# A change to a kernel

A Trainium2 kernel in raw Bass. Each change is traced through the code before it is run; then its result is given, and at the end why.

## The inputs

From the reference program:

~~~python
D_MODEL = 1024
BATCH = 1
SEQ = 256
DEPTH = 2
EPS = 1e-6
NEG_INF = -1e30
FORCE_SCORE = 1e9
HEAD_DIM = 64
ATT_SCALE = HEAD_DIM ** -0.5
NSA_HEADS = 8
NSA_KV_GROUPS = 2
NSA_HPG = NSA_HEADS // NSA_KV_GROUPS
CMP_LEN = 32
CMP_STRIDE = 16
CMP_HIDDEN = 2 * HEAD_DIM
SEL_LEN = 64
SEL_TOPN = 16
WINDOW = 512
NSA_QBLOCK = 64
SB_HEADS = 8
SB_QBLOCK = 128
NSA_Q_W = NSA_HEADS * HEAD_DIM
NSA_KV_W = NSA_KV_GROUPS * HEAD_DIM
NSA_GATE_W = 3 * NSA_HEADS
SB_W = SB_HEADS * HEAD_DIM
ATT_SPLIT_W = [NSA_Q_W] + [NSA_KV_W] * 6 + [NSA_GATE_W] + [SB_W] * 3
ATT_IN_W = sum(ATT_SPLIT_W)
ATT_OUT_W = NSA_Q_W + SB_W
HGRN_EXPAND = 128
HGRN_HEADS = D_MODEL // HGRN_EXPAND
HGRN_DK = HGRN_EXPAND
HGRN_W = HGRN_HEADS * HGRN_DK
HGRN_DV = D_MODEL // HGRN_HEADS
HGRN_CHUNK = 64
REC_IN_W = 2 * HGRN_W + 2 * HGRN_HEADS * HGRN_DV
MOE_GROUPS = 4
MOE_EPG = 8
MOE_EXPERTS = MOE_GROUPS * MOE_EPG
MOE_TOPK = 2
MOE_FF = 256
N_ATT = (DEPTH + 1) // 2
N_REC = DEPTH // 2
~~~

The reference program's inputs, by name, type and shape:

~~~text
x: float32 [1, 256, 1024]
norm_mix: float32 [2, 1024]
norm_ffn: float32 [2, 1024]
att_w_in: float32 [1, 1024, 2840]
att_w_out: float32 [1, 1024, 1024]
cmp_pe_k: float32 [1, 32, 64]
cmp_w1_k: float32 [1, 2048, 128]
cmp_w2_k: float32 [1, 128, 64]
cmp_pe_v: float32 [1, 32, 64]
cmp_w1_v: float32 [1, 2048, 128]
cmp_w2_v: float32 [1, 128, 64]
rec_w_in: float32 [1, 1024, 4096]
rec_lb_logits: float32 [2, 1024]
rec_gnorm: float32 [1, 128]
rec_w_out: float32 [1, 1024, 1024]
moe_w_grp: float32 [2, 1024, 4]
moe_b_grp: float32 [2, 4]
moe_w_exp: float32 [2, 1024, 32]
moe_b_exp: float32 [2, 32]
moe_w_gate: float32 [2, 32, 1024, 256]
moe_w_up: float32 [2, 32, 1024, 256]
moe_w_down: float32 [2, 32, 256, 1024]
final_norm: float32 [1024]
~~~

## The kernel

This version passes the check below. Parts that the changes do not touch are left out, as marked.

~~~python
from contextlib import ExitStack
import concourse.bass as bass
from concourse import mybir
F32 = mybir.dt.float32
F32R = mybir.dt.float32r
I32 = mybir.dt.int32
ALU = mybir.AluOpType
ACT = mybir.ActivationFunctionType
AX = mybir.AxisListType
P = 128
T = 256
TT = T // P
D = 1024
KD = D // P
# ... lines 15 to 17 left out
DH = 64
# ... lines 19 to 41 left out
U_Q, U_KV, U_WG, U_CMP, U_QB, U_KB, U_VB, U_WO = range(8)
ATT_UNITS = 9
REC_UNITS = 10
BASE_REC = ATT_UNITS
# ... lines 46 to 67 left out
HIGH_BEFORE = {"q": 0, "kv": 4, "wg": 8, "att": 9, "mix0": 21, "rec": 29, "mix1": 61}
LOW_POOL = {"att": 0, "mix0": 12, "rec": 20, "mix1": 36}
LOW_DVE = {"q": 0, "kv": 4, "wg": 8, "rec": 9}
assert HIGH_BEFORE["mix1"] == 9 + ATT_QUARTERS + MIX_QUARTERS + REC_QUARTERS
READY = {"ident": 1, "eps": 2, "kv2_zero": 3, "later": 4, "rec": 5, "rec_zero": 7}
class Chain:
    def __init__(self, eng, semaphore, base=0):
        self.eng, self.semaphore, self.base, self.n = eng, semaphore, base, 0
    def __call__(self, ins):
        self.n += 1
        ins.then_inc(self.semaphore, 1)
        self.eng.wait_ge(self.semaphore, self.base + self.n)
class Arena:
    def __init__(self, tensor):
        self.tensor, self.at = tensor, 0
    def __call__(self, *shape):
        n = 1
        for s in shape:
            n *= s
        ap = self.tensor[:, self.at:self.at + n]
        self.at += n
        assert self.at <= self.tensor.shape[1], self.at
        if len(shape) == 2:
            return ap.rearrange("p (a b) -> p a b", a=shape[0])
        if len(shape) == 3:
            return ap.rearrange("p (a b c) -> p a b c", a=shape[0], b=shape[1])
        if len(shape) == 4:
            return ap.rearrange("p (a b c d) -> p a b c d", a=shape[0], b=shape[1], c=shape[2])
        return ap
def spread(ap, axis, n):
    a = ap.unsqueeze(axis)
    shape = list(a.shape)
    shape[axis] = n
    return a.broadcast_to(shape)
def hybrid_trunk(nc, x, norm_mix, norm_ffn, att_w_in, att_w_out, cmp_pe_k, cmp_w1_k, cmp_w2_k, cmp_pe_v,
                 cmp_w1_v, cmp_w2_v, rec_w_in, rec_lb_logits, rec_gnorm, rec_w_out, moe_w_grp, moe_b_grp,
                 moe_w_exp, moe_b_exp, moe_w_gate, moe_w_up, moe_w_down, final_norm, out):
    ctx = ExitStack()
    with ctx:
        address = {}
        def sb(name, shape, dt=F32):
            address[name] = (nc.sbuf_base + 31) // 32 * 32
            return ctx.enter_context(nc.sbuf_tensor(name, shape, dt))
        class Signals(dict):
            def __missing__(self, name):
# ... lines 113 to 119 stand in the diff
        xT = sb("xT", [P, KD, T])
        xg_parts = xg[:, :, :].rearrange("p t (k j) -> p t k j", k=KD)
        gain = sb("gain", [P, D])
        ident = sb("ident", [P, P])
        ones = sb("ones", [P, P])
        earlier = sb("earlier", [P, P])
        iota_slot = sb("iota_slot", [P, CAP])
        rank = sb("rank", [P, NE])
        iota_i = sb("iota_i", [P, NE], I32)
        norm_sum = sb("norm_sum", [P, 2 * NL + 1, TT])
        norm_part = sb("norm_part", [P, 2, TT, 4])
        norm_rstd = sb("norm_rstd", [P, 2 * NL + 1, TT])
        eps_col = sb("eps_col", [P, 1])
        w_route = sb("w_route", [P, KD, GR + NE])
        b_route = sb("b_route", [P, GR + NE])
        logit = sb("logit", [P, TT, GR + NE])
        route_t = sb("route_t", [P, 4, TT, NE])
        route_s = sb("route_s", [P, 16, TT])
        chosen = sb("chosen", [P, 2, TT, NE])
        member = sb("member", [P, TT, NE])
        slot_of = sb("slot_of", [P, TT, NE])
        share = sb("share", [P, TT, NE])
        weight = sb("weight", [P, 2, TT])
        passes_f = sb("passes_f", [P, PASS_MAX])
        passes = [sb(f"passes{l}", [1, 1], I32) for l in range(NL)]
        lb_rows = sb("lb_rows", [P, P])[:, :]
        gnorm = sb("gnorm", [P, RV])[:, :]
        arena_t = sb("arena", [P, 19600])
        psum = ctx.enter_context(nc.psum_tensor("psum", [P, 8, 512], F32))
        def bank(b):
            return psum[:, b, :]
        spare = arena_t[:, 0:SPARE * UW].rearrange("p (s w) -> p s w", s=SPARE)
        tail = SPARE * UW
        a = Arena(arena_t)
        qT = a(4, T)
        kv2 = a(2, NSA_G + 1, T)
        ksw = a(2, T)
        vsw = a(TT, 280)
        scores_at = a.at
        scores = a(2, HPG, T)
        probsT = a(2, TT, 512)
        cp = a(TT, NSA_H, 32)
        pcT = a(NSA_G, T)
# ... lines 163 to 236 left out
        mix_hi = rounded("mix_hi", [P, 8, T], "arena", 4 * tail)
        mix_lo = rounded("mix_lo", [P, 8, T], "xT")
# ... lines 239 to 245 left out
        def half_parts(base, m):
            return w_hi[:, m % 2], w_lo[:, RING_SLOT[base + m // 2], :, m % 2 * 256:(m % 2 + 1) * 256]
        def split_low(eng, base, r, stage):
            eng.wait_ge(s["w_high"], HIGH_BEFORE[stage] + r + 1)
            on_dve = stage == "kv" or stage == "rec" and r % 2 == 0
            eng.tensor_tensor(quarter_lo(base, r), quarter(base, r), quarter_hi(r).bitcast(F32), ALU.subtract)\
                .then_inc(s["w_low_dve" if on_dve else "w_low_pool"], 1)
# ... lines 253 to 269 left out
        def load(sp, dst, parts, arrived):
            for i, (part, src) in enumerate(parts):
                sp.dma_start(part(dst), src).then_inc(arrived if i < 2 else s["cmp_w1_rest"], 16)
# ... lines 273 to 278 left out
        def down_slots(l, last=False):
# ... lines 280 to 301 left out
        def load_down(sp, l, q, last=False):
# ... lines 303 to 308 left out
        def _(sp):
# ... lines 310 to 334 left out
            for l in range(NL):
                if l:
                    for i, parts in enumerate(plan_rec):
                        if i < 2:
                            sp.wait_ge(s["gate_up0"], NQ * more + NQ - 1)
                        elif i < FIRST_REC:
                            sp.wait_ge(s["down0"], NQ * more + NQ)
                        load_ring(sp, BASE_REC + i, parts)
                first = list(first_units(l))
                def load_first(c):
                    sp.wait_ge(s["unit_used"], FIRST_NEEDED[l][c])
                    load(sp, gate_up_slots(l, 0)[c], first[c], s[f"first_loaded{c}"])
# ... lines 347 to 396 left out
        def _(pool):
# ... lines 398 to 424 left out
            for dst, fill in ((cmask, NEG), (cvis, 0.0)):
                link(pool.affine_select(out=dst[:, :, :], in_=dst[:, :, :], compare_op=ALU.is_ge, fill=fill,
# ... lines 427 to 438 left out
            link(pool.tensor_scalar(iota_slot[:, :], rank[:, 0:CAP], 1.0, None, ALU.add))
# ... lines 440 to 449 left out
            for r in range(MIX_QUARTERS):
                split_low(pool, U_WO, r, "mix0")
# ... lines 452 to 487 left out
            pool.wait_ge(s["w_low_pool"], LOW_POOL["mix1"])
# ... lines 489 to 506 left out
        def _(act):
            link = Chain(act, s["act_chain"])
            def norm(v, t, buf):
# ... lines 510 to 512 left out
                else:
                    act.wait_ge(s["h_done"], H_NEEDED[v][t])
# ... lines 515 to 525 left out
            def split_mix(l, r):
                if r == 0:
                    act.wait_ge(*((s["rec_psum"], REC_QUARTERS) if l else (s["proj_psum"], 12)))
                if r >= 4:
                    act.wait_ge(s["mix_psum"], 8 * l + r // 2 * 2 - 2)
                split_high(BASE_REC + 8 if l else U_WO, r)
            def mix_and_norm(l):
                v = 2 * l + 1
                for m in range(4):
                    for r in (2 * m + 4, 2 * m + 5):
                        if r < MIX_QUARTERS:
                            split_mix(l, r)
                    for t in range(TT):
                        act.wait_ge(s["h_done"], 12 * l + 2 * m + t + 1)
# ... lines 540 to 566 left out
            def proj(n):
# ... lines 568 to 572 left out
                elif n == 2:
                    last = None
                    for kv in range(2):
                        for g in range(NSA_G):
                            part = bank(0)[g * DH:(g + 1) * DH, kv * T:(kv + 1) * T]
                            act.activation(kv2[0:DH, kv, g, :], part, ACT.Copy).then_inc(s["kv2_done"], 1)
                            last = act.activation(kv2[DH:P, kv, g, 0:T - 1], part[:, 1:T], ACT.Copy)
# ... lines 580 to 582 left out
                elif n == 4:
                    act.activation(vsw[:, 0, :], src[:, 0:280], ACT.Copy).then_inc(s["proj_even"], 1)
                elif n == 6:
                    act.activation(qbT[:, 0:2, :], src.rearrange("p (a t) -> p a t", a=2), ACT.Copy,
                                   scale=DH ** -0.5).then_inc(s["proj_even"], 1)
                elif n == 8:
                    act.activation(kbT[:, 0:2, :], src.rearrange("p (a t) -> p a t", a=2), ACT.Copy)\
                        .then_inc(s["proj_even"], 1)
                elif n == 10:
# ... lines 592 to 616 left out
            act.activation(vc4, bank(5)[:, 64:192].rearrange("p (g d) -> p g d", g=2), ACT.Copy)\
                .then_inc(s["cmp_kv_done"], 1)
            act.wait_ge(s["proj_even"], 3)
            act.wait_ge(s["proj_odd"], 3)
            act.activation(gates, vsw[:, :, C_GATE - C_KW:280], ACT.Exp, scale=-1.0)\
                .then_inc(s["gate_exp"], 1)
            for r in range(4):
                if r % 2 == 0:
                    act.wait_ge(s["proj_psum"], 3 + r // 2)
                split_high(U_QB, r)
            act.wait_ge(s["cmp_shifted"], 1)
            act.activation(cs, cs, ACT.Exp).then_inc(s["cmp_probs"], 1)
            def exps(u):
                nk = P * (u // 4 + 1)
                act.wait_ge(s["nsa_max"], u + 1)
                for i in range(HPG):
                    v = scores[:, u % 2, i, 0:nk]
                    act.activation(v, v, ACT.Exp, bias=stat[:, u % 2, 0, i:i + 1],
                                   accum_out=stat[:, u % 2, 1, i:i + 1]).then_inc(s["nsa_exp"], 1)
            def exp_ln(hd):
                act.wait_ge(s["sb_abs"], hd + 1)
                v = ztmp[:, hd % 2, :]
                link(act.activation(v, v, ACT.Exp))
                act.activation(v, v, ACT.Ln, bias=1.0).then_inc(s["sb_ln"], 1)
            exps(0)
            for u in range(8):
                if u + 1 < 8:
                    exps(u + 1)
                else:
                    exp_ln(0)
                n = PROJ_AT.get(u)
                if n in (6, 8, 10):
                    proj(n)
                if n in (6, 7, 8, 9):
                    act.wait_ge(s["proj_psum"], n + 1)
                    for r in (2 * n - 8, 2 * n - 7):
                        split_high(U_QB, r)
                if u == 0:
                    act.wait_ge(s["cmp_pT"], 1)
                    act.activation(pcT, bank(3).rearrange("p (g t) -> p g t", g=2), ACT.Copy)\
                        .then_inc(s["cmp_pT_done"], 1)
                act.wait_ge(s["nsa_pT"], u + 1)
# ... lines 659 to 664 stand in the diff
                               ACT.Copy).then_inc(s["oT_high"], 1)
            exp_ln(1)
# ... lines 667 to 674 stand in the diff
                act.activation(za[:, hd % 3, :], bank(SB_BANKS[hd])[:, 0:384], ACT.Exp).then_inc(s["sb_a"], 1)
            def route(l):
                act.wait_ge(s["route_diff"], l + 1)
                for t in range(TT):
                    act.activation(route_t[:, 3, t, 0:GR], logit[:, t, 0:GR], ACT.Exp,
                                   bias=route_s[:, 0, t:t + 1], accum_out=route_s[:, 1, t:t + 1])\
                        .then_inc(s["route_exp"], 1)
                act.activation(route_s[:, 5, :], route_s[:, 4, :], ACT.Exp).then_inc(s["route_exp"], 1)
            def gathered(l, n):
                act.wait_ge(s[f"gathered{l}"], 2 * n + 1)
                act.activation(gatheredT[:, 0:4, :], bank(0).rearrange("p (k c) -> p k c", k=4), ACT.Copy)\
                    .then_inc(s[f"gatheredT{l}"], 1)
            def silu(l, n):
                act.wait_ge(s[f"gate_up{l}"], n + 1)
                act.activation(egate, bank(3)[:, 0:FF], ACT.Exp, scale=-1.0).then_inc(s[f"egate{l}"], 1)
                act.wait_ge(s[f"egate{l}"], 3 * n + 1)
                act.activation(egate, egate, ACT.Ln, bias=1.0).then_inc(s[f"egate{l}"], 1)
                act.wait_ge(s[f"egate{l}"], 3 * n + 2)
                act.activation(egate, egate, ACT.Exp, scale=-1.0).then_inc(s[f"egate{l}"], 1)
            def turned(l, n):
                act.wait_ge(s[f"hid_psum{l}"], n + 1)
                act.activation(hidT, bank(4)[:, 0:FF].rearrange("p (j c) -> p j c", j=KF), ACT.Copy)\
                    .then_inc(s[f"hidT{l}"], 1)
                act.activation(shareT, bank(4)[:, FF:2 * FF].rearrange("p (t c) -> p t c", t=TT), ACT.Copy)\
                    .then_inc(s[f"shareT{l}"], 1)
            def rows(l, n):
                act.wait_ge(s[f"down{l}"], n + 1)
                act.activation(y_rows[:, 0:512], bank(5), ACT.Copy).then_inc(s[f"y_rows{l}"], 1)
            def body(l, n):
                gathered(l, n)
                turned(l, n - 1)
                silu(l, n)
                rows(l, n - 1)
            def experts(l):
                route(l)
                gathered(l, 0)
                silu(l, 0)
                body(l, 1)
                with act.Fori(1, NQ // 2) as i:
                    body(l, 2 * i)
                    body(l, 2 * i + 1)
                turned(l, NQ - 1)
# ... lines 717 to 730 left out
            def split_rec(r):
                if r == 0:
                    act.wait_ge(s["down0"], NQ * more + NQ)
                elif r >= 4:
# ... lines 735 to 753 left out
            def decay_exps(hh, first):
                sl = slice(4 * hh, 4 * hh + 4)
                if first:
# ... lines 757 to 804 left out
            for r in range(4):
                split_mix(1, r)
# ... lines 807 to 819 left out
            for b in range(4):
                act.wait_ge(s["recT_psum"], b + 1)
                act.activation(mix_hi[:, 4 * (b % 2):4 * (b % 2) + 4, (b // 2) * P:(b // 2 + 1) * P],
# ... lines 823 to 828 left out
        def _(dve):
            link = Chain(dve, s["dve_chain"])
            def norm(v, t):
# ... lines 832 to 836 left out
                rows, dst, g = h[:, t, :], xg[:, t, :], gain[:, :]
                if v < 2 * NL:
                    rows = rows.rearrange("p (j k) -> p j k", k=KD)
                    dst = xg_parts[:, t].rearrange("p k j -> p j k")
                    g = g.rearrange("p (j k) -> p j k", k=KD)
                dve.scalar_tensor_tensor(out=dst, in0=rows, scalar=norm_rstd[:, v, t:t + 1],
# ... lines 843 to 867 left out
            def proj(n):
                dve.wait_ge(s["proj_psum"], n + 1)
                src = bank(n % 2)
                pair = src.rearrange("p (a t) -> p a t", a=2)
                if n in (1, 7):
                    dst = (qT if n == 1 else qbT)[:, 2:4, :]
                    ins = dve.tensor_scalar(dst, pair, DH ** -0.5, None, ALU.mult)
                elif n == 3:
                    ins = dve.tensor_copy(ksw, pair)
                elif n == 5:
                    ins = dve.tensor_copy(vsw[:, 1, :], src[:, 0:280])
                elif n == 9:
                    ins = dve.tensor_copy(kbT[:, 2:4, :], pair)
# ... lines 881 to 897 left out
            for kv in range(2):
                link(dve.tensor_scalar(cmp_x[:, kv, :], hidden[:, kv, 0:NSA_G * NC],
                                       cmp_bias[:, kv:kv + 1], None, ALU.add))
            link(dve.tensor_tensor(cmp_g, cmp_x, cmp_x, ALU.mult))
            link(dve.tensor_scalar(cmp_g, cmp_g, GELU_B, 1.0, ALU.mult, ALU.add))
            dve.tensor_tensor(cmp_g, cmp_g, cmp_x, ALU.mult).then_inc(s["cmp_inner"], 1)
            dve.wait_ge(s["cmp_exp"], 1)
            link(dve.tensor_scalar(cmp_g, cmp_g, 1.0, None, ALU.add))
# ... lines 906 to 914 left out
            link(dve.tensor_scalar(gates, gates, 1.0, None, ALU.add))
            link(dve.reciprocal(gates, gates))
            dve.wait_ge(s["cmp_scores"], 1)
            for t in range(TT):
                for g in range(NSA_G):
                    c = t * HPG * NC
                    link(dve.tensor_tensor(cs[:, t, g * HPG:(g + 1) * HPG], bank(4 + g)[:, c:c + HPG * NC]
                                           .rearrange("p (h c) -> p h c", h=HPG),
                                           spread(cmask[:, t, :], 1, HPG), ALU.add))
# ... lines 924 to 927 left out
            def mask(u):
# ... lines 929 to 936 left out
                dve.tensor_tensor(v.rearrange("p (g j) k -> p g j k", g=NSA_G), src, m, ALU.add)\
# ... lines 938 to 952 left out
            def sb_abs(hd):
                dve.wait_ge(s["sb_z"], hd + 1)
                if hd >= 3:
                    dve.wait_ge(s["sb_e"], hd - 2)
                z, r = bank(SB_BANKS[hd])[:, 0:384], zt[:, hd % 3, :]
                link(dve.tensor_scalar(r, z, 0.0, None, ALU.max))
                dve.scalar_tensor_tensor(out=ztmp[:, hd % 2, :], in0=r, scalar=-2.0, in1=z,
                                         op0=ALU.mult, op1=ALU.add).then_inc(s["sb_abs"], 1)
            mask(0)
            dve.wait_ge(s["cmp_probs"], 1)
            link(dve.tensor_reduce(cstat[:, 1, :], flat, AX.X, ALU.add))
# ... lines 964 to 966 left out
                                   gates[:, :, 0:NSA_H], ALU.mult))
            link(dve.tensor_tensor(flat, flat, spread(cstat[:, 3, :], 2, NC), ALU.mult))
            for t in range(TT):
                dve.tensor_tensor(cp[:, t, :, 0:NC], cs[:, t], spread(cvis[:, t, :], 1, NSA_H), ALU.mult)\
                    .then_inc(s["cmp_p_done"], 1)
            for u in range(8):
                if u + 1 < 8:
                    mask(u + 1)
                scale(u)
                if PROJ_AT.get(u) in (7, 9, 11):
                    proj(PROJ_AT[u])
                if u == 7:
                    sb_abs(0)
                    sb_abs(1)
                if u >= 4:
                    dve.wait_ge(s["nsa_pT"], u + 1)
                    if u >= 6:
                        dve.wait_ge(s["nsa_pv"], u - 1)
                    dve.tensor_copy(probsT[:, u % 2, 1, :], bank(3)).then_inc(s["nsa_pT_odd"], 1)
            def out_low(a, b):
                dve.tensor_tensor(mix_lo[:, a:a + 2, :], bank(b).rearrange("p (a t) -> p a t", a=2),
                                  mix_hi[:, a:a + 2, :].bitcast(F32), ALU.subtract).then_inc(s["oT_low"], 1)
            def sb_out(b):
                dve.wait_ge(s["sb_pv"], 4 * b + 4)
                link(dve.tensor_copy(mix_hi[:, 4 + 2 * b:6 + 2 * b, :], bank(2 + b).rearrange("p (a t) -> p a t", a=2)))
                out_low(4 + 2 * b, 2 + b)
            for hd in range(SB_H):
                dve.wait_ge(s["sb_ln"], hd + 1)
                dve.tensor_tensor(zt[:, hd % 3, :], zt[:, hd % 3, :], ztmp[:, hd % 2, :], ALU.add)\
                    .then_inc(s["sb_t"], 1)
                if hd == 0:
                    for g in range(NSA_G):
                        dve.wait_ge(s["oT_high"], g + 1)
                        dve.wait_ge(s["proj_psum"], 12)
                        out_low(2 * g, 6 + g)
                if hd + 2 < SB_H:
                    sb_abs(hd + 2)
                if hd == 6:
                    sb_out(0)
            sb_out(1)
            def add_mix(l, banks):
                v = 2 * l + 1
# ... lines 1009 to 1017 stand in the diff
                for t in range(TT):
                    xT_half(v, t)
            def route(l):
                dve.wait_ge(s["route_psum"], l + 1)
                dve.wait_ge(s["route_loaded"], 64 * (l + 1))
                for t in range(TT):
                    ins = dve.tensor_tensor(logit[:, t, :], bank(4 + t)[:, 0:GR + NE], b_route[:, :], ALU.add)
                    ins.then_inc(s["route_logit"], 1)
                dve.wait_ge(s["route_logit"], TT * (l + 1))
                lg, le = logit[:, :, 0:GR], logit[:, :, GR:]
                t0, t1 = route_t[:, 0], route_t[:, 1]
                link(dve.tensor_reduce(route_s[:, 0, :], lg, AX.X, ALU.max, negate=True))
                link(dve.tensor_tensor(t0[:, :, 0:GR], lg, spread(route_s[:, 0, :], 2, GR), ALU.add))
                link(dve.scalar_tensor_tensor(out=t0[:, :, 0:GR], in0=t0[:, :, 0:GR], scalar=0.0,
                                              in1=spread(rank[:, 0:GR], 1, TT), op0=ALU.is_lt, op1=ALU.add))
                link(dve.tensor_reduce(route_s[:, 2, :], t0[:, :, 0:GR], AX.X, ALU.min))
                link(dve.tensor_tensor(t1[:, :, 0:GR], spread(rank[:, 0:GR], 1, TT),
                                       spread(route_s[:, 2, :], 2, GR), ALU.not_equal))
                for t in range(TT):
                    link(dve.scalar_tensor_tensor(out=t0[:, t, :].rearrange("p (g e) -> p g e", g=GR),
                                                  in0=spread(t1[:, t, 0:GR], 2, EPG), scalar=NEG,
                                                  in1=le[:, t, :].rearrange("p (g e) -> p g e", g=GR),
                                                  op0=ALU.mult, op1=ALU.add))
                for k in range(2):
                    link(dve.tensor_reduce(route_s[:, 6 + k, :], t0, AX.X, ALU.max))
                    link(dve.tensor_tensor(t1, t0, spread(route_s[:, 6 + k, :], 2, NE), ALU.is_lt))
                    link(dve.tensor_tensor(t1, t1, spread(rank[:, :], 1, TT), ALU.add))
                    link(dve.tensor_reduce(route_s[:, 3, :], t1, AX.X, ALU.min))
                    link(dve.tensor_tensor(chosen[:, k], spread(rank[:, :], 1, TT),
                                           spread(route_s[:, 3, :], 2, NE), ALU.is_equal))
                    if k == 0:
                        link(dve.scalar_tensor_tensor(out=t0, in0=chosen[:, 0], scalar=3.0 * NEG, in1=t0,
                                                      op0=ALU.mult, op1=ALU.add))
                dve.tensor_tensor(route_s[:, 4, :], route_s[:, 7, :], route_s[:, 6, :], ALU.subtract)\
                    .then_inc(s["route_diff"], 1)
                dve.tensor_tensor(member[:, :, :], chosen[:, 0], chosen[:, 1], ALU.add)\
                    .then_inc(s["member_done"], 1)
                dve.wait_ge(s["route_exp"], 3 * (l + 1))
                link(dve.tensor_scalar(route_s[:, 10, :], route_s[:, 5, :], 1.0, None, ALU.add))
                link(dve.tensor_tensor(route_s[:, 11, :], route_s[:, 10, :], route_s[:, 1, :], ALU.mult))
                link(dve.reciprocal(weight[:, 0, :], route_s[:, 11, :]))
                link(dve.tensor_tensor(weight[:, 1, :], weight[:, 0, :], route_s[:, 5, :], ALU.mult))
                dve.wait_ge(s["slot_psum"], l + 1)
                dve.wait_ge(s["member_done"], l + 1)
                link(dve.scalar_tensor_tensor(out=slot_of[:, :, :],
                                              in0=bank(6)[:, 0:TT * NE].rearrange("p (t e) -> p t e", t=TT),
                                              scalar=1.0, in1=member[:, :, :], op0=ALU.add, op1=ALU.mult))
            def shares_and_rounds(l):
                link(dve.tensor_tensor(route_t[:, 1], chosen[:, 0], spread(weight[:, 0, :], 2, NE), ALU.mult))
                link(dve.tensor_tensor(share[:, :, :], chosen[:, 1], spread(weight[:, 1, :], 2, NE), ALU.mult))
                link(dve.tensor_tensor(share[:, :, :], share[:, :, :], route_t[:, 1], ALU.add))
# ... lines 1069 to 1073 left out
                link(dve.tensor_reduce(route_s[:, 9, 0:1], passes_f[:, 0:PASS_MAX - 1], AX.X, ALU.add))
# ... lines 1075 to 1079 left out
            def add_rows(l, m, done):
                dve.wait_ge(s[f"added{l}"], 4 * m + 4)
                for i, b in enumerate(COMBINE_BANKS):
# ... lines 1083 to 1085 left out
                    dve.tensor_tensor(v, bank(b), v, ALU.add).then_inc(done, 1)
# ... lines 1087 to 1111 left out
            def experts(l):
# ... lines 1113 to 1132 left out
                with dve.If(more > 0):
                    with dve.Fori(0, more) as r:
                        dve.tensor_scalar(slot_of[:, :, :], slot_of[:, :, :], -float(CAP), None, ALU.add)\
# ... lines 1136 to 1144 left out
                add_rows(l, NQ * more + NQ - 1, s["h_done"])
# ... lines 1146 to 1162 left out
            link(dve.tensor_tensor(lbt[:, 2, :], lbt[:, 0, :], lbt[:, 1, :], ALU.add))
            link(dve.reciprocal(lbt[:, 3, :], lbt[:, 2, :]))
            link(dve.tensor_tensor(lbt[:, 0, :], lbt[:, 0, :], lbt[:, 3, :], ALU.mult))
            def key(m):
                v = rA[:, 2 * m:2 * m + 2, :]
                dve.wait_ge(s["rec_f"], m + 1)
                link(dve.tensor_scalar(v, v, 1.0, None, ALU.add))
# ... lines 1170 to 1172 left out
            def cumulate(hh):
# ... lines 1174 to 1176 left out
                dve.tensor_tensor_scan(flat_cum, reset, rC[:, sl, :].rearrange("p h t -> p (h t)"), 0.0,
                                       ALU.mult, ALU.add).then_inc(s["rec_cum"], 1)
# ... lines 1179 to 1200 left out
            for m in range(16):
# ... lines 1202 to 1205 left out
                elif m < 8:
# ... lines 1207 to 1220 left out
            for c in range(NCH - 1):
# ... lines 1222 to 1225 left out
                else:
                    for hd in range(RH):
                        d = slice(hd * RV, (hd + 1) * RV)
                        dve.scalar_tensor_tensor(out=states[c][:, d], in0=states[c - 1][:, d],
                                                 scalar=decay[:, hd, c:c + 1], in1=kv[:, d],
                                                 op0=ALU.mult, op1=ALU.add).then_inc(s["state_done"], 1)
# ... lines 1232 to 1242 left out
            for b in range(4):
                dve.wait_ge(s["recT_high"], b + 1)
                part = (slice(None), slice(4 * (b % 2), 4 * (b % 2) + 4), slice(b // 2 * P, (b // 2 + 1) * P))
                dve.tensor_tensor(mix_lo[part], bank(b).rearrange("p (k t) -> p k t", k=4),
                                  mix_hi[part].bitcast(F32), ALU.subtract).then_inc(s["recT_low"], 1)
# ... lines 1248 to 1250 left out
        def _(pe):
# ... lines 1252 to 1272 left out
            def tile_T(dst, lhs):
                for k in range(KD):
                    last = pe.matmul(dst, lhs(k), xT[:, k, :], start=(k == 0), stop=(k == KD - 1))
                return last
            def tile_rows(dst, t, rhs):
                for k in range(KD):
                    last = pe.matmul(dst, xT[:, k, t * P:(t + 1) * P], rhs(k), start=(k == 0), stop=(k == KD - 1))
                return last
            def three(dst, ready, a_hi, a_lo, b_hi, b_lo, a_first):
                for k in range(KD):
                    pe.matmul(dst, a_hi(k), b_hi(k), start=(k == 0), stop=False)
                    if a_first:
                        pe.matmul(dst, a_hi(k), b_lo(k), start=False, stop=False)
                    else:
                        pe.matmul(dst, a_lo(k), b_hi(k), start=False, stop=False)
                if ready is not None:
                    pe.wait_ge(*ready)
                for k in range(KD):
                    if a_first:
                        last = pe.matmul(dst, a_lo(k), b_hi(k), start=False, stop=(k == KD - 1))
                    else:
                        last = pe.matmul(dst, a_hi(k), b_lo(k), start=False, stop=(k == KD - 1))
                return last
            def proj(n):
# ... lines 1297 to 1307 left out
                elif n in (4, 5):
# ... lines 1309 to 1312 left out
                elif n in (6, 7, 8, 9):
                    for i in range(2):
                        r = 2 * (n - 6) + i
                        pe.wait_ge(s["w_low_pool"], LOW_POOL["att"] + r + 1)
# ... lines 1317 to 1319 left out
                else:
                    pe.wait_ge(s["w_low_pool"], LOW_POOL["att"] + 2 * (n - 6) + 2)
                    high, low = half_parts(U_QB, n - 6)
                    for t in range(TT):
                        last = three(b[:, t * 256:(t + 1) * 256], None, lambda k: x_hi[:, k, t * P:(t + 1) * P],
                                     lambda k: x_lo[:, t, k, :], lambda k: high[:, k, :],
                                     lambda k: low[:, k, :], True)
                last.then_inc(s["proj_psum"], 1)
            def free_units(k):
                pe.drain().then_inc(s["unit_used"], k)
# ... lines 1330 to 1332 left out
            free_units(1)
# ... lines 1334 to 1339 left out
            free_units(1)
# ... lines 1341 to 1361 left out
            free_units(2)
# ... lines 1363 to 1371 left out
                        last = pe.matmul(bank(4 + g)[:, c:c + NC], q_of(g * HPG + i, t), kcT[g * DH:(g + 1) * DH, :],
                                         start=True, stop=True)
            last.then_inc(s["cmp_scores"], 1)
            def nsa_scores(u):
                t, br, half, nk = u // 4, u // 2 % 2, u % 2, P * (u // 4 + 1)
                if u == 0:
                    pe.wait_ge(s["cmp_shifted"], 1)
                    pe.wait_ge(s["proj_odd"], 2)
                else:
                    pe.wait_ge(s["nsa_masked"], u)
                for j in range(2):
                    for g in range(NSA_G):
                        last = pe.matmul(bank(4 + g)[:, j * nk:(j + 1) * nk], q_of(g * HPG + 2 * half + j, t),
                                         ksw[g * DH:(g + 1) * DH, br, 0:nk], start=True, stop=True)
                last.then_inc(s["nsa_scores"], 1)
            def nsa_T(u):
                pe.wait_ge(s["nsa_scaled"], u + 1)
                if u >= 1:
                    pe.wait_ge(s["nsa_pT_even"], u)
                if u >= 5:
                    pe.wait_ge(s["nsa_pT_odd"], u - 4)
                for kb in range(u // 4 + 1):
                    for i in range(HPG):
                        last = pe.transpose(bank(2 + kb)[:, i * P:(i + 1) * P],
                                            scores[:, u % 2, i, kb * P:(kb + 1) * P], ident[:, :])
                last.then_inc(s["nsa_pT"], 1)
            def nsa_pv(u):
                t, br, half = u // 4, u // 2 % 2, u % 2
                pe.wait_ge(s["nsa_pT_even"], u + 1)
                if u >= 4:
                    pe.wait_ge(s["nsa_pT_odd"], u - 3)
                for kb in range(t + 1):
                    for g in range(NSA_G):
                        acc = bank(6 + g).rearrange("p (a t) -> p a t", a=2)
                        for par in range(2):
                            i = 2 * g + par
                            last = pe.matmul(acc[par * DH:(par + 1) * DH, half, t * P:(t + 1) * P],
                                             vsw[:, kb, br * P + g * DH:br * P + (g + 1) * DH],
                                             probsT[:, u % 2, kb, i * P:(i + 1) * P],
                                             start=False, stop=True, skip_group_check=True)
                last.then_inc(s["nsa_pv"], 1)
            def sb_z(pair):
                if pair == 0:
# ... lines 1415 to 1424 stand in the diff
                              start=True, stop=True, skip_group_check=True)
                for hd in (2 * pair, 2 * pair + 1):
                    p0 = hd % 2 * DH
                    pe.matmul(bank(SB_BANKS[hd])[:, T:T + P], kbT[p0:p0 + DH, pair, P:T], qbT[p0:p0 + DH, pair, P:T],
                              start=False, stop=True, skip_group_check=True).then_inc(s["sb_z_raw"], 1)
                for hd in (2 * pair, 2 * pair + 1):
                    pe.wait_ge(s["sb_z_raw"], hd + 1)
                    pe.matmul(bank(SB_BANKS[hd]).rearrange("p (a n) -> p a n", a=2)[:, :, 0:P], ident_r[:, :],
                              spread(before_r[:, :], 1, 2), start=False, stop=True, skip_group_check=True)\
                        .then_inc(s["sb_z"], 1)
            def sb_e(hd):
                pe.wait_ge(s["sb_t"], hd + 1)
                z, t = bank(SB_BANKS[hd]), zt[:, hd % 3, :]
                pe.matmul(z[:, 0:T], later_own, t[:, 0:T], start=False, stop=True, skip_group_check=True)
                pe.matmul(z[:, P:T], later_all, t[:, T:T + P], start=False, stop=True, skip_group_check=True)
                pe.matmul(z[:, T:T + P], later_own, t[:, T:T + P], start=False, stop=True, skip_group_check=True)\
                    .then_inc(s["sb_e"], 1)
            def sb_pv(pair):
                pe.wait_ge(s["sb_a"], 2 * pair + 2)
                acc = bank(2 + pair // 2)[:, pair % 2 * T:(pair % 2 + 1) * T]
                for kb in range(2):
                    for hd in (2 * pair, 2 * pair + 1):
                        p0, p = hd % 2 * DH, za[:, hd % 3, :]
                        out_t, of = (acc[p0:p0 + DH, P:T], p[:, T:T + P]) if kb else (acc[p0:p0 + DH, :], p[:, 0:T])
                        last = pe.matmul(out_t, vb[:, kb, hd * DH:(hd + 1) * DH], of, start=(kb == 0 and pair % 2 == 0),
                                         stop=True, skip_group_check=True)
                last.then_inc(s["sb_pv"], 2)
            nsa_scores(0)
            for u in range(8):
                if u + 1 < 8:
                    nsa_scores(u + 1)
                if u == 1:
                    pe.wait_ge(s["cmp_pT_done"], 1)
                    for i in range(HPG):
                        for g in range(NSA_G):
                            last = pe.matmul(bank(6 + g)[i % 2 * DH:(i % 2 + 1) * DH, i // 2 * T:(i // 2 + 1) * T],
                                             vc4[i * 32:(i + 1) * 32, g, :], pcT[i * 32:(i + 1) * 32, g, :],
                                             start=(i < 2), stop=True, skip_group_check=True)
                        if i % 2:
                            last.then_inc(s["cmp_pv"], 1)
                            pe.wait_ge(s["cmp_pv"], i // 2 + 1)
                if u >= 1:
                    nsa_pv(u - 1)
                if u in PROJ_AT:
                    proj(PROJ_AT[u])
                    if PROJ_AT[u] in (7, 9, 11):
                        free_units(1)
                if u == 0:
                    pe.wait_ge(s["cmp_p_done"], 2)
                    for g in range(NSA_G):
                        for t in range(TT):
                            last = pe.transpose(bank(3)[:, g * T + t * P:g * T + (t + 1) * P],
                                                cp[:, t, g * HPG:(g + 1) * HPG, :].rearrange("p h c -> p (h c)"),
                                                ident[:, :])
                    last.then_inc(s["cmp_pT"], 1)
                if u == 7:
                    sb_z(0)
# ... lines 1482 to 1511 stand in the diff
                              lambda j: high[:, j, :], lambda j: low[:, j, :], True).then_inc(s["mix_psum"], 1)
                    if m % 2:
# ... lines 1514 to 1521 stand in the diff
                pe.wait_ge(s["route_loaded"], 64 * (l + 1))
                for t in range(TT):
                    pe.wait_ge(s["xT_front"], TT * (2 * l + 1) + t + 1)
                    pe.wait_ge(s["xT_back"], TT * (2 * l + 1) + t + 1)
                    last = tile_rows(bank(4 + t)[:, 0:GR + NE], t, lambda k: w_route[:, k, :])
                last.then_inc(s["route_psum"], 1)
                keep_clock(ROUTE, 3)
                pe.wait_ge(s["member_done"], l + 1)
                both = member[:, :, :].rearrange("p t e -> p (t e)")
                pe.matmul(bank(6)[:, 0:2 * NE], earlier[:, :], both, start=True, stop=True, skip_group_check=True)
                pe.matmul(bank(6)[:, NE:2 * NE], ones[:, :], member[:, 0, :], start=False, stop=True,
                          skip_group_check=True).then_inc(s["slot_psum"], 1)
                pe.matmul(bank(7)[:, 0:NE], ones[:, :], member[:, 0, :], start=True, stop=False)
                pe.matmul(bank(7)[:, 0:NE], ones[:, :], member[:, 1, :], start=False, stop=True)\
                    .then_inc(s["total_psum"], 1)
            def combine(l, m, gathers=None):
                pe.wait_ge(s[f"shareT{l}"], m + 1)
                pe.wait_ge(s[f"y_rows{l}"], 2 * m + 2)
                for i, b in enumerate(COMBINE_BANKS):
                    t, half = divmod(i, 2)
                    if i == 2 and gathers is not None:
                        pe.wait_ge(s[f"gatheredT{l}"], 2 * gathers + 2)
                    pe.matmul(bank(b), shareT[:, t, :], y_rows[:, half * 512:(half + 1) * 512],
                              start=True, stop=True).then_inc(s[f"combined{l}"], 1)
            def gather(l, n):
                pe.wait_ge(s[f"slots{l}"], n + 1)
                for k in range(KD):
                    for t in range(TT):
                        last = pe.matmul(bank(k // 4)[:, k % 4 * P:(k % 4 + 1) * P], xg_parts[:, t, k, :],
                                         slots[:, t].rearrange("p e c -> p (e c)"), start=(t == 0), stop=(t == TT - 1))
                    if k % 4 == 3:
                        last.then_inc(s[f"gathered{l}"], 1)
            def gate_up(l, n, e, k, w):
                return pe.matmul(bank(3)[e * CAP:(e + 1) * CAP, :].rearrange("p (w f) -> p w f", w=2),
                                 gatheredT[:, k, e * CAP:(e + 1) * CAP], w, start=(k == 0), stop=(k == KD - 1))
            def first_gate_up(l):
                pe.wait_ge(s[f"gatheredT{l}"], 2)
                for c in range(KD // 2):
                    pe.wait_ge(s[f"first_loaded{c}"], 32 * (l + 1))
                    w = gate_up_slots(l, 0)[c].rearrange("p (w e r f) -> p w e r f", w=2, e=QE, r=2)
                    for r in range(2):
                        for e in range(QE):
# ... lines 1564 to 1651 left out
            for m in range(8):
# ... lines 1653 to 1655 left out
                for i in range(2):
                    r = 2 * m + i
                    if i:
                        pe.wait_ge(s["w_low_pool"], LOW_POOL["rec"] + m + 1)
# ... lines 1660 to 1664 left out
                if m % 2:
                    free_units(1)
            for m in range(8, 16):
# ... lines 1668 to 1672 left out
                pe.wait_ge(s["w_low_pool"], LOW_POOL["rec"] + m + 1)
                high, low = half_parts(BASE_REC, m)
                for t in range(TT):
                    three(bank(4 + m % 4)[:, t * 256:(t + 1) * 256], None,
                          lambda k: x_hi[:, k, t * P:(t + 1) * P], lambda k: x_lo[:, t, k, :],
                          lambda k: high[:, k, :], lambda k: low[:, k, :], True).then_inc(s["rec_psum"], 1)
                if m % 2:
                    free_units(1)
# ... lines 1681 to 1714 left out
            for t in range(TT):
                pe.wait_ge(s["rec_a_masked"], 4)
                acc = psum[:, 4 + 2 * t:6 + 2 * t, :].rearrange("p b n -> p (b n)")
                for hd in range(RH):
                    d = slice(hd * P, (hd + 1) * P)
                    pe.matmul(acc[:, d], aMv[:, t * RH + hd, :], rv[:, t, d], start=(hd % 4 == 0), stop=True,
                              skip_group_check=True)
                for c in (2 * t, 2 * t + 1):
                    if c == 0:
                        continue
                    pe.wait_ge(s["state_done"], RH * c)
                    for hd in range(RH):
                        d = slice(hd * P, (hd + 1) * P)
                        last = pe.matmul(acc[c % 2 * CH:(c % 2 + 1) * CH, d], r3[:, hd, c * CH:(c + 1) * CH],
                                         states[c - 1][:, d], start=False, stop=True, skip_group_check=True)
# ... lines 1730 to 1758 left out
~~~

## The check

Each version is built for the chip and then run in the instruction-level simulator with its race detector on. The run must end, and the outputs must be finite and agree with the reference within bounds. A version can fail by a data race, a semaphore race, a deadlock, NaN or inf, wrong values, a read of memory that it has not written, or a refusal by the build. The simulator fills memory that was never written with NaN and refuses most reads of bytes that still belong to an earlier tile.

## Change 1, to the kernel above

~~~diff
--- before.py
+++ after.py
@@ -113,7 +113,7 @@
                 self[name] = ctx.enter_context(nc.semaphore(name))
                 return self[name]
         s = Signals()
-        SB_BANKS = (4, 5, 0, 1, 6, 7, 4, 5)
+        SB_BANKS = (4, 5, 0, 1, 4, 5, 0, 1)
         ring = sb("ring", [P, NU, UW])
         h = sb("h", [P, TT, D])
         xg = sb("xg", [P, TT, D])
@@ -659,6 +659,8 @@
                 if u >= 2:
                     act.wait_ge(s["nsa_pv"], u - 1)
                 act.activation(probsT[:, u % 2, 0, :], bank(2), ACT.Copy).then_inc(s["nsa_pT_even"], 1)
+            for r in (0, 1):
+                split_mix(0, r)
             act.wait_ge(s["nsa_pv"], 8)
             for g in range(NSA_G):
                 act.activation(mix_hi[:, 2 * g:2 * g + 2, :], bank(6 + g).rearrange("p (a t) -> p a t", a=2),
@@ -667,8 +669,8 @@
             for hd in range(SB_H):
                 if hd + 2 < SB_H:
                     exp_ln(hd + 2)
-                if hd < 4:
-                    split_mix(0, hd)
+                if hd in (1, 3):
+                    split_mix(0, 2 + hd // 2)
                 act.wait_ge(s["sb_e"], hd + 1)
                 if hd >= 3:
                     act.wait_ge(s["sb_pv"], (hd - 3) // 2 * 2 + 2)
@@ -1009,9 +1011,10 @@
                 for m in range(4):
                     for t in range(TT):
                         c = slice(m * 256, (m + 1) * 256)
-                        dve.wait_ge(s["mix_psum"], 8 * l + 2 * m + t + 1)
-                        dve.tensor_tensor(h[:, t, c], bank(banks[m % 2 * 2 + t])[:, 0:256],
-                                          h[:, t, c], ALU.add).then_inc(s["h_done"], 1)
+                        apart = l or m >= 2
+                        dve.wait_ge(s["mix_psum"], 8 * l + 2 * m + (t if apart else 1) + 1)
+                        part = bank(banks[m % 2 * 2 + t])[:, 0:256] if apart else bank(6 + m)[:, t * 256:(t + 1) * 256]
+                        dve.tensor_tensor(h[:, t, c], part, h[:, t, c], ALU.add).then_inc(s["h_done"], 1)
                         if m == 3 and t == 0:
                             norm(v, 0)
                 norm(v, 1)
@@ -1415,10 +1418,8 @@
                     pe.wait_ge(s["nsa_masked"], 8)
                     pe.wait_ge(s["proj_odd"], 6)
                     pe.wait_ge(s["proj_even"], 6)
-                elif pair == 2:
-                    pe.wait_ge(s["oT_low"], 2)
-                elif pair == 3:
-                    pe.wait_ge(s["sb_a"], 2)
+                elif pair >= 2:
+                    pe.wait_ge(s["sb_a"], 2 * pair - 2)
                 for hd in (2 * pair, 2 * pair + 1):
                     p0 = hd % 2 * DH
                     pe.matmul(bank(SB_BANKS[hd])[:, 0:T], kbT[p0:p0 + DH, pair, 0:P], qbT[p0:p0 + DH, pair, :],
@@ -1482,30 +1483,55 @@
                     sb_z(1)
                 nsa_T(u)
             nsa_pv(7)
+            def mix_part(m, t, heads):
+                pe.wait_ge(s["w_low_pool"], LOW_POOL["mix0"] + 2 * m + 2)
+                if m == 0 and t == 0:
+                    pe.wait_ge(s["oT_high"], 2)
+                    pe.wait_ge(s["oT_low"], 2 if heads[0] == 0 else 4)
+                high, low = half_parts(U_WO, m)
+                dst = bank(6 + m)[:, t * 256:(t + 1) * 256]
+                for j in heads:
+                    own, rest = (v[:, j, t * P:(t + 1) * P] for v in (mix_hi, mix_lo))
+                    first = heads[0] == 0 and j == 0 and t == 0
+                    pe.matmul(dst, own, high[:, j, :], start=first, stop=False, skip_group_check=True)
+                    pe.matmul(dst, own, low[:, j, :], start=False, stop=False, skip_group_check=True)
+                    last = pe.matmul(dst, rest, high[:, j, :], start=False, stop=(j == KD - 1), skip_group_check=True)
+                return last
+            front, back = range(KD // 2), range(KD // 2, KD)
             pe.wait_ge(s["nsa_pT_even"], 8)
             pe.wait_ge(s["nsa_pT_odd"], 4)
             sb_e(0)
             sb_e(1)
+            sb_e(2)
+            mix_part(0, 0, front)
             sb_z(2)
-            sb_e(2)
             sb_e(3)
             sb_pv(0)
+            mix_part(0, 1, front)
+            sb_e(4)
             sb_z(3)
-            sb_e(4)
             sb_e(5)
             sb_pv(1)
+            mix_part(1, 0, front)
             sb_e(6)
             sb_e(7)
             sb_pv(2)
+            mix_part(1, 1, front)
             sb_pv(3)
             def mix(l, base, banks, tile_ready=None):
                 for m in range(4):
+                    if l == 0 and m < 2:
+                        for t in range(TT):
+                            mix_part(m, t, back).then_inc(s["mix_psum"], 1)
+                        if m % 2:
+                            free_units(1)
+                        continue
                     pe.wait_ge(s["w_low_pool"], LOW_POOL[f"mix{l}"] + 2 * m + 2)
                     high, low = half_parts(base, m)
                     for t in range(TT):
                         if m == 0 and tile_ready:
                             tile_ready(t)
-                        if m >= 2:
+                        if l and m >= 2:
                             pe.wait_ge(s["h_done"], 12 * l + 2 * (m - 2) + t + 1)
                         three(bank(banks[m % 2 * 2 + t])[:, 0:256], None,
                               lambda j: mix_hi[:, j, t * P:(t + 1) * P], lambda j: mix_lo[:, j, t * P:(t + 1) * P],
@@ -1514,8 +1540,6 @@
                         free_units(1)
                 for t in range(TT):
                     transposes(2 * l + 1, t)
-            pe.wait_ge(s["oT_high"], 2)
-            pe.wait_ge(s["oT_low"], 4)
             pe.wait_ge(s["sb_a"], SB_H)
             mix(0, U_WO, (0, 1, 4, 5))
             def route(l):
~~~

### Trace

1. Hunks in order.
   - `SB_BANKS` becomes `(4, 5, 0, 1, 4, 5, 0, 1)`, so heads 4 to 7 leave banks 6, 7, 4, 5 for 4, 5, 0, 1.
   - ACT runs `split_mix(0, 0)` and `(0, 1)` before `nsa_pv` 8. These touch `w_hi` and `w_high`.
   - In the ACT head loop, quarters 2 and 3 move to hd 1 and 3.
   - `add_mix` reads layer 0, m 0 and 1 from halves of banks 6 and 7, waiting `mix_psum` for both t.
   - `sb_z` pairs 2 and 3 wait `sb_a` 2 and 4.
   - PE gains `mix_part`, interleaved with the stick-breaking heads. `mix` gets a branch for l=0, m<2, and its `h_done` wait is for l=1 only.
   - The `oT_high` and `oT_low` waits before `mix(0, ...)` move into `mix_part`.

2. Bank reuse by heads 4 to 7. Pair 2 writes banks 4 and 5 with `start=True` after `sb_a` 2. The `sb_a` increments come from ACT's Exp reads of heads 0 and 1. Each read waits `sb_e` hd+1, which follows `sb_t`, which follows DVE's `sb_abs(hd)` on its own queue. All readers of heads 0 and 1 are therefore behind. Pair 3 waits `sb_a` 4, which covers heads 2 and 3 in banks 0 and 1. The wait `2 * pair - 2` gives 2 and 4, as needed.

3. Do row tiles collide on PE? `sb_z` uses K=64 operands at partitions 0 and 64. The Trainium skill's PSUM page says two TensorE writes from different row tiles into one bank at once collide. Head 4 (p0=0) uses bank 4 and head 5 (p0=64) uses bank 5. Within a head, the full-row `ident_r` matmul waits `sb_z_raw`. Earlier full-row `sb_e` writes to those banks are complete, since `sb_a` depends on them. The interleaved `mix_part` goes to 6 and 7 only. No collision follows.

4. Early `split_mix(0, 0)`. Could `w_hi` still be in use? At r == 0, ACT waits `("proj_psum", 12)`, so every projection has finished reading both halves. Projections 10 and 11 in turn waited `w_low_pool` 10 and 12, so Pool's att reads of `w_hi` are finished too. Could `w_hi` share bytes with live NSA scratch? The att quarters already fill both halves during the NSA loop, so an alias with live scratch would conflict there as well. Quarters 0 to 3 fill halves 0 and 1 once, and r ≥ 4 still waits `mix_psum` 2 or 4. The `w_high` order stays 0, 1, 2, 3, matching `HIGH_BEFORE["mix0"]` = 21: 4 + 4 + 1 + 12.

5. Does that early wait block? PE's projections run in the `u in PROJ_AT` loop, and no printed PE wait up to `nsa_pv(7)` needs anything ACT issues after its own u loop. DVE's `probsT` copies are likewise behind only `nsa_pT` and `nsa_pv`. The WO load guard is left out. The old place of `split_mix(0, 0)` also preceded every later `free_units`, so no new unit release is demanded.

6. PE chain run by hand. Sequence: `sb_e(0..2)`, part(0,0), `sb_z(2)`, `sb_e(3)`, `sb_pv(0)`, part(0,1), `sb_e(4)`, `sb_z(3)`, `sb_e(5)`, `sb_pv(1)`, part(1,0), `sb_e(6)`, `sb_e(7)`, `sb_pv(2)`, part(1,1), `sb_pv(3)`.
   - `sb_t` 3 needs `sb_ln` 3, which needs `sb_abs` 3 and thus `sb_z` 3, made in u=7.
   - part(0,0) needs `w_low_pool` 14, which needs `w_high` 23: ACT's pre-loop splits. It needs `oT_low` 2: DVE at hd=0, before `sb_abs(2)`.
   - `sb_z(2)` needs `sb_a` 2. ACT at hd=1 needs `exp_ln(3)`, `sb_abs` 4, `sb_z` 4 and `sb_e` 2, all earlier.
   - DVE `sb_abs(4)` at hd=2 needs `sb_z` 5 and `sb_e` 2. ACT `exp_ln(4)` then passes.
   - `sb_e(3)` needs `sb_t` 4, with `sb_ln` 4 done at ACT hd=1; DVE reaches it after `sb_abs(4)`.

7. Remaining trips.
   - ACT hd=3 needs `sb_abs` 6 (`sb_z` 6, `sb_e` 3), `sb_e` 4 and `sb_pv` 2, giving `sb_a` 4.
   - `sb_e(4)` needs `sb_t` 5, from `exp_ln(4)`. It is placed before `sb_z(3)`, and DVE emits `sb_t` 5 before blocking in `sb_abs(6)` on `sb_z` 7. `sb_z(3)` then has `sb_a` 4.
   - ACT hd=4 waits `exp_ln(6)`, thus `sb_z` 7: issued. `sb_e(5)` needs `sb_t` 6, available from `exp_ln(5)`.
   - part(1,0) needs `w_low_pool` 16, so `w_high` 25: ACT split quarter 3 at hd=3.
   - ACT hd=5 needs `sb_pv` 4, from `sb_pv(1)` with `sb_a` 4. DVE's `sb_out(0)` at hd=6 also needs only `sb_pv` 4.
   - ACT hd=7 needs `sb_pv` 6, from `sb_pv(2)` with `sb_a` 6; hd=7's `sb_e` 8 comes before it. `sb_pv(3)` gets `sb_a` 8. No cycle.

8. `mix_part` against banks 6 and 7. The NSA output there is read by ACT (`oT_high`) and DVE (`out_low(2 * g, 6 + g)`). part(0,0) waits both at 2, and part(1,*) follows on the same queue. Operands: `mix_hi` and `mix_lo` heads 0 to 3 are written by those same reads. The back heads 4 to 7 come from `sb_out`, whose `mix_hi` copy is linked before `out_low`, and the back part of m=0 t=0 waits `oT_low` 4. Front reads and `sb_out` writes are different j, so nothing overlaps.

9. Accumulation bits. The start matmul is only front, t=0, j=0. The skill's PSUM page says it clears the bits of the whole 2 KiB bank over the written quadrants, so t=1's first matmul without start overwrites columns 256:512. Nothing else starts in banks 6 or 7 before the back half: `sb_e` and `sb_z` use 0, 1, 4, 5 and `sb_pv` uses 2 and 3. Each product trio is hi·hi, hi·lo, lo·hi over eight j, the same sum as `three`.

10. `add_mix`. Could DVE read bank 6 while PE writes t=1 there? For l=0, m=0 it waits `mix_psum` 2 for both t, and for m=1 it waits 4. The counts are one per `mix_part` back call, so m=2 gives 5 and 6, and m=3 gives 7 and 8, as before. With l=1, `apart` is true and the old path holds.

11. m=2 and m=3 in layer 0 go to banks 0, 1, 4, 5. Their last users are heads 4 to 7, and `pe.wait_ge(s["sb_a"], SB_H)` stands before `mix`. No m 0 or 1 data lie there, so dropping `h_done` for l=0 is sound. `free_units(1)` still occurs at m=1 and m=3.

12. After `mix`, `transposes(1, t)` runs; its banks and any filler matmuls are left out. A transpose of normalised rows must follow DVE's `norm`, which is issued after all m 0 and 1 additions on DVE's in-order queue. A filler write into bank 6 or 7 ahead of that cannot be excluded, but no printed line shows one.

13. Weighing: no fault is found in the printed lines. The riskiest new access is the front accumulation in banks 6 and 7 over the NSA output, closed by `pe.wait_ge(s["oT_low"], 2 if heads[0] == 0 else 4)` together with `oT_high` 2. The remaining risk is an unseen user of banks 6 or 7 around `transposes`. The forecast is a pass.

Verdict before the run: it passes the check (chance of passing: 85 in 100).

### Result

The version passed the check. It also gave the right result on a Trainium2 chip.

## Why change 1 passed

A near version deadlocked:

~~~text
DeadlockException: Deadlock detected!
simulate(): machine quiescent with 51 timeline(s) still parked — deadlock:
  core 0 I-1013: parked on SemWait { wait: SyncWait { sync_type: semaphore, id: 171, ant_name: Some("sb_abs"), wait_mode: sem_ge_imm, wait_value: Some(5), wait_reg: None }, receive_overhead_ns: 8 }
  core 0 I-104: parked on SemWait { wait: SyncWait { sync_type: semaphore, id: 113, ant_name: Some("sb_pv"), wait_mode: sem_ge_imm, wait_value: Some(8), wait_reg: None }, receive_overhead_ns: 0 }
[cut]
~~~

From that version to this one:

~~~diff
--- before.py
+++ after.py
@@ -1493,5 +1493,5 @@
                 for j in heads:
                     own, rest = (v[:, j, t * P:(t + 1) * P] for v in (mix_hi, mix_lo))
-                    first = heads[0] == 0 and j == 0
+                    first = heads[0] == 0 and j == 0 and t == 0
                     pe.matmul(dst, own, high[:, j, :], start=first, stop=False, skip_group_check=True)
                     pe.matmul(dst, own, low[:, j, :], start=False, stop=False, skip_group_check=True)
@@ -1504,15 +1504,15 @@
             sb_e(1)
             sb_e(2)
+            mix_part(0, 0, front)
+            sb_z(2)
             sb_e(3)
-            sb_z(2)
             sb_pv(0)
-            mix_part(0, 0, front)
+            mix_part(0, 1, front)
+            sb_e(4)
             sb_z(3)
-            sb_e(4)
             sb_e(5)
             sb_pv(1)
-            mix_part(0, 1, front)
+            mix_part(1, 0, front)
             sb_e(6)
-            mix_part(1, 0, front)
             sb_e(7)
             sb_pv(2)
~~~

The easiest place to break this change is the place of `sb_z(2)` in PE's in-order issue. PE now runs `sb_e(2)`, `mix_part(0, 0, front)`, `sb_z(2)`, `sb_e(3)`.

`sb_e(3)` waits `sb_t` 4, which DVE gives at hd=3. On its queue DVE first passes `sb_abs(hd + 2)` at hd=2, that is `sb_abs(4)`, which waits `sb_z` 5. That count comes from `sb_z(2)`. Since `sb_z(2)` needs `sb_a` 2, and ACT at hd=1 needs only counts up to `sb_e` 2 and `sb_abs` 4, it can issue first.

The near version had `sb_e(3)` ahead of `sb_z(2)`. PE then waits for `sb_t` 4, DVE for `sb_z` 5, and ACT in `exp_ln(4)` for `sb_abs` 5. The message names `sb_abs` with `wait_value: Some(5)`; the PE and DVE waits are cut, so they come from the code. The rule is the code's own cycle of waits.

The near version also lacked `and t == 0`. By the Trainium skill's PSUM page, a start for t=1 clears the whole bank's bits, so the back half would overwrite t=0's front sum. Not run: it stopped before that.

The trace in hindsight. The forecast was right. Step 6 decided it: it puts `sb_z(2)` before DVE's `sb_abs(4)`, which "needs `sb_z` 5", and `sb_t` 4 after that. Step 9 closes the shared bank's start bit.

Step 5 has one false clause: "DVE's `probsT` copies are likewise behind only `nsa_pT` and `nsa_pv`". At u=7 the copy also follows `sb_abs(0)` and `sb_abs(1)`, which wait `sb_z` 1 and 2; PE issues `sb_z(0)` before `nsa_T(7)`, so nothing blocks.

The WO load guard in step 5, the quarter layout in step 4 and `transposes` in step 12 rested on left-out lines. The pass shows they raised no fault in this run.

To carry over. When PE work is reordered among pipelined heads, follow each wait through the consumer's whole queue order: a head's `sb_e` can depend on a later head's `sb_z` because DVE runs `sb_abs` ahead by two.
